# A change to a kernel

A Trainium2 kernel in Tile. Each change is traced through the code before it is run; then its result is given, and at the end why.

## The inputs

From the reference program:

~~~python
D_MODEL = 1024
BATCH = 1
SEQ = 256
DEPTH = 2
GRID_W = 64
Q_BLOCK = 128
HEAD_DIM = 64
ROPE_THETA = 10000.0
EPS = 1e-6
NEG_INF = -1e30
A_HEADS = 8
A_KV_HEADS = 2
B_HEADS = 8
B_BRANCHES = ((128, 1), (512, 4), (2048, 16))
NUM_BUCKETS = 32
REL_MAX_DISTANCE = 1024
C_HEADS = 16
C_Q_RANK = 256
C_KV_RANK = 128
C_NOPE_DIM = 64
C_ROPE_DIM = 32
C_V_DIM = 64
D_FF = 4 * D_MODEL
A_Q_W = A_HEADS * HEAD_DIM
A_KV_W = A_KV_HEADS * HEAD_DIM
B_W = B_HEADS * HEAD_DIM
AB_IN_W = A_Q_W + 2 * A_KV_W + 3 * B_W
AB_OUT_IN = A_Q_W + B_W
C_DOWN_W = C_Q_RANK + C_KV_RANK + C_ROPE_DIM
C_QK_DIM = C_NOPE_DIM + C_ROPE_DIM
C_OUT_IN = C_HEADS * C_V_DIM
N_EVEN = (DEPTH + 1) // 2
N_ODD = DEPTH // 2
N_EVEN_2 = (DEPTH + 1) // 2
N_ODD_2 = DEPTH // 2
MIX_WIDTH = D_MODEL
HALF = MIX_WIDTH // 2
ML_HEADS = 4
ML_HD = HALF // ML_HEADS
ML_CHUNK = 64
FOX_HEADS = 8
FOX_HD = HALF // FOX_HEADS
FOX_QBLOCK = 128
SSM_HEADDIM = 64
SSM_HEADS = HALF // SSM_HEADDIM
SSM_GROUPS = 2
SSM_CONV = 4
def setup_inputs(seed=0):
    out = dict(first_inputs(seed))
    for name, value in second_inputs(seed + 1).items():
        if name != "x":
            out[name + "_2"] = value
    return out
def setup_inputs(seed=0):
    import zlib
    import numpy as np
    out = dict(_drawn_inputs(seed))
    spreads = {}
    factors = {'norm_mix_g': 7.033,
     'a_q_norm_g': 8.0,
     'a_k_norm_g': 8.0,
     'c_q_norm_g': 8.0,
     'c_kv_norm_g': 8.0,
     'ev_ml_norm_2': 8.0,
     'od_conv_b_2': 8.0,
     'od_d_skip_2': 8.0,
     'od_ssm_norm_2': 8.0,
     'od_pool_b_2': 8.0,
     'od_pool_scale_2': 3.003,
     'ffn_conv_b_2': 6.512}
    for name, (base, spread) in spreads.items():
        noise = np.random.default_rng([zlib.crc32(name.encode()), seed]).standard_normal(out[name].shape)
        drawn = base * np.exp(spread * noise) if base else spread * noise
        out[name] = __import__('jax').numpy.asarray(drawn.astype(out[name].dtype))
    for name, factor in factors.items():
        out[name] = (out[name] * factor).astype(out[name].dtype)
    return out
~~~

## The kernel

This version passes the check below. Parts that the changes do not touch are left out, as marked.

~~~python
import math
from contextlib import ExitStack
import numpy as np
import concourse.bass as bass
import concourse.tile as tile
from concourse import mybir
from concourse._compat import with_exitstack
F32 = mybir.dt.float32
F32R = mybir.dt.float32r
AF = mybir.ActivationFunctionType
ALU = mybir.AluOpType
AX = mybir.AxisListType
P = 128
S = 256
D = 1024
KT = D // P
# ... lines 17 to 19 left out
RAWS = 3
# ... lines 21 to 25 left out
    return np.concatenate([np.arange(a, b) for a, b in spans])
def _mla_q_cols(pair):
    out = []
    for h in (2 * pair, 2 * pair + 1):
# ... lines 30 to 33 left out
        rope = [x1, x2, x2, x1]
        out += [nope, *rope] if h % 2 == 0 else [*rope, nope]
    return np.concatenate(out)
def weight_plan():
    plan = []
    def xs(name, idx, cols, kts=range(KT), nk=4):
# ... lines 40 to 56 left out
    def ffn(idx):
        cc = lambda t: _cols((128 * t, 128 * t + 128), (N_FF2 + 128 * t, N_FF2 + 128 * t + 128))
        xs("ffn_w_up_2", idx, np.concatenate([cc(0), cc(1)]))
        for i in range(1, 11):
            ws("ffn_w_up_2", idx, cc(2 * i))
            ws("ffn_w_up_2", idx, cc(2 * i + 1))
            if i >= 2:
                down("ffn_w_down_2", idx, [2 * (i - 2), 2 * (i - 2) + 1])
        for d in (9, 10):
            down("ffn_w_down_2", idx, [2 * d, 2 * d + 1])
# ... lines 67 to 96 left out
    xs("od_w_in_2", 0, np.arange(1544, 2056))
    down("od_w_out_2", 0, [4, 5, 6, 7, 0, 1, 2, 3])
    ffn(1)
    return plan
def lay_weights(inputs):
    parts, sizes = [], []
    src = {}
    def block(name, idx, kts, cols):
        key = (name, idx)
        if key not in src:
            w = np.asarray(inputs[name])[idx]
            src[key] = w.reshape(w.shape[0] // P, P, w.shape[1])
        w = src[key]
# ... lines 110 to 115 left out
    for name, idx, kts, cols in weight_plan():
        if "|" in name:
# ... lines 118 to 120 left out
            b = np.concatenate([block("c_w_uq", 0, [0, 1], qc), block("c_w_ukv", 0, [0], kn)], axis=1)
# ... lines 122 to 124 left out
        sizes.append(b.shape[1])
    return np.concatenate(parts), sizes
def shape_tables():
    f = np.float32
    t = {}
    def angles(pos, dim):
        inv = f(10000.0) ** (-np.arange(0, dim, 2, dtype=f) / f(dim))
        return pos.astype(f)[:, None] * inv[None, :].astype(f)
    def tok(a):
        return a.reshape(2, P, -1).transpose(1, 0, 2).reshape(P, -1).astype(f)
    row, col = np.repeat(np.arange(4), 64), np.tile(np.arange(64), 4)
    ang = np.concatenate([angles(row, 32), angles(col, 32)], axis=-1)
    c, s = np.cos(ang).astype(f), np.sin(ang).astype(f)
    t["rope_ax"] = np.concatenate([tok(np.concatenate([c, c], 1)), tok(np.concatenate([-s, s], 1))], axis=1)
    ang = angles(np.arange(S), 32)
    c, s = np.cos(ang).astype(f), np.sin(ang).astype(f)
    t["rope_k"] = np.concatenate([tok(np.concatenate([c, c], 1)), tok(np.concatenate([-s, s], 1))], axis=1)
    sc = f(96.0 ** -0.5)
    rope = np.concatenate([c.T, c.T, -s.T, s.T], 0) * sc
    ones = np.full((64, S), sc, f)
    t["rope_q"] = np.concatenate([np.concatenate([ones, rope], 0), np.concatenate([rope, ones], 0)], axis=1).astype(f)
    off = np.arange(-255, 256)
    n = np.abs(off)
    nf = np.maximum(n, 1).astype(f)
# ... lines 149 to 161 stand in the diff
    t["mask_s"] = np.concatenate([np.where(i[:, None] <= i[None, :], 0, NEG).astype(f), z], 1)
    pw = np.zeros((4, S, S), f)
    tt = np.arange(S)
    for g, w in enumerate((2, 4, 8, 16)):
        for a in range(S):
            lo = max(a + 1 - w, 0)
# ... lines 168 to 171 left out
    t["ident"] = np.eye(P, dtype=f)
    return {k: np.ascontiguousarray(v, dtype=f) for k, v in t.items()}
class Kern:
    def __init__(self, ctx, tc, a, sizes, stop=None):
# ... lines 176 to 178 left out
        self.wraw = pool("wraw", RAWS)
# ... lines 180 to 182 left out
        self.scrp = pool("scr", 1)
        self.gb = pool("gb", 2)
        self.tn = pool("tn", 24)
        psum = bass.MemoryType.PSUM
# ... lines 187 to 189 left out
        self.dram = pool("dram", 1, space=bass.MemoryType.DRAM)
        self.bg, self.bgcost, self.marks, self.deferred = [], 0.0, set(), []
        self.sizes = sizes
        self.off = np.concatenate([[0], np.cumsum([P * n for n in sizes])]).tolist()
        self.raw, self.w = {}, {}
        self.n_dma = self.n_split = self.n_free = 0
        self.freed = set()
        self.blocks = {}
        for i, (name, idx, *_) in enumerate(weight_plan()):
# ... lines 199 to 202 left out
    def ps(self, shape, kind="s"):
        pool = {"acc": self.p_acc, "s": self.p_s, "o": self.p_o}[kind]
        return pool.tile(shape, F32, tag=kind, name=kind)
    def scr(self, shape):
        return self.scrp.tile(shape, F32, tag="s4", name="s4", bufs=3)
    def scr2(self, shape):
        return self.scrp.tile(shape, F32, tag="s2", name="s2", bufs=5)
    def tiny(self, n):
        return self.tn.tile([P, n], F32, tag="tiny", name="tiny")
# ... lines 212 to 219 stand in the diff
                out=t[:, :n], in_=self.a["weights"][self.off[i]:self.off[i + 1]].rearrange("(p n) -> p n", p=P)
            )
            self.raw[i] = t
            self.n_dma += 1
    def split_step(self):
        i = self.n_split
        n = self.sizes[i]
# ... lines 227 to 231 left out
        raw = self.raw[i]
        a, b = self.part, min(self.part + SUB, n)
        self.nc.scalar.activation(out=hi[:, a:b], in_=raw[:, a:b], func=AF.Copy)
        self.nc.vector.tensor_tensor(out=lo[:, a:b], in0=raw[:, a:b], in1=hi[:, a:b].bitcast(F32), op=ALU.subtract)
        self.part = b
        if b == n:
            del self.raw[i]
            self.part = 0
            self.n_split += 1
            self.dmas()
    def can_split(self):
        return self.n_split < min(self.n_free + RING, len(self.sizes))
    def piece(self, name, nk):
        i = self.blocks[name].pop(0)
        while self.n_split <= i:
            assert self.can_split(), (name, i, self.n_free)
            self.split_step()
        n = self.sizes[i]
# ... lines 250 to 252 left out
    def free(self, *pieces):
        self.freed |= {p[0] for p in pieces}
        while self.n_free in self.freed:
            self.n_free += 1
    def tick(self, ns):
# ... lines 258 to 263 left out
        while self.bgcost > 0 and self.bg:
# ... lines 265 to 277 left out
    def later(self, ns):
        for e in self.deferred:
            e[0] -= ns
        while self.deferred and self.deferred[0][0] <= 0:
            self.deferred.pop(0)[1]()
    def defer(self, ns, fn):
        self.deferred.append([ns, fn])
    def flush(self):
        while self.deferred:
            self.deferred.pop(0)[1]()
    def wait(self, mark):
        while mark not in self.marks:
            yield None
    def need(self, *marks):
        for mark in marks:
            while mark not in self.marks:
# ... lines 294 to 297 left out
    def mm(self, out, lhsT, rhs, start=True, stop=True):
        self.nc.tensor.matmul(out, lhsT=lhsT, rhs=rhs, start=start, stop=stop)
    def tr(self, out, in_):
        self.nc.tensor.transpose(out, in_, self.ident)
    def mm3x(self, out, xh, xl, wh, wl, start, stop):
        self.mm(out, xh, wh, start, False)
        self.mm(out, xh, wl, False, False)
        self.mm(out, xl, wh, False, stop)
    def mm3w(self, out, xh, xl, wh, wl, start, stop):
        self.mm(out, wh, xh, start, False)
        self.mm(out, wh, xl, False, False)
        self.mm(out, wl, xh, False, stop)
    def split_from(self, hi, lo, src):
        self.nc.scalar.activation(out=hi, in_=src, func=AF.Copy)
        self.nc.vector.tensor_tensor(out=lo, in0=src, in1=hi.bitcast(F32), op=ALU.subtract)
    def xt_tile(self):
        t = self.xp.tile([P, 2, KT, S], F32R, tag="xt", name="xt")
        return t
    def unit_x(self, w, xt, ncols, npieces, post, mid=None, kind="acc"):
# ... lines 317 to 324 stand in the diff
                    pieces.append(self.piece(w, nk))
# ... lines 326 to 331 stand in the diff
                if h == 1:
                    self.free(pieces[j])
            post(h, acc)
    def unit_w(self, w, xt, post, kind="acc", nkt=KT):
        pc = self.piece(w, nkt)
        _, wh, wl = pc
        acc = self.ps([P, 2, S], kind)
        for j in range(2):
            for kt in range(nkt):
                self.mm3w(acc[:, j], xt[:, 0, kt], xt[:, 1, kt], wh[:, kt, j * P:j * P + P],
                          wl[:, kt, j * P:j * P + P], kt == 0, kt == nkt - 1)
                self.tick(3 * 109)
        self.free(pc)
        post(acc)
    def down_piece(self, acc, pc, x, h, start, stop, cs=(0, 1)):
        _, wh, wl = pc
# ... lines 348 to 354 left out
    def down_last(self, acc, pcs, xs, post, mid, start=False):
        n = len(pcs)
        for h in range(2):
            for c in range(2):
                for i in range(n):
                    if h == 1 and c == 1 and i == n - 1:
                        mid()
                    self.down_piece(acc, pcs[i], xs[i], h, start and i == 0, i == n - 1, (c,))
                post(h, c, acc[h][c])
# ... lines 364 to 383 stand in the diff
        return g
    def rms_part(self, h, g, dst):
        nc, res = self.nc, self.res
        ss = self.tiny(2)
        junk = self.scr2([P, 512])
        for c in range(2):
            nc.scalar.activation(out=junk, in_=res[:, h, c * 512:c * 512 + 512], func=AF.Square,
                                 accum_out=ss[:, c:c + 1])
        tot = self.tiny(1)
        nc.vector.tensor_tensor(out=tot, in0=ss[:, 0:1], in1=ss[:, 1:2], op=ALU.add)
        rs = self.rstd(tot, 1.0 / D, 0)
        for c in range(2):
            sl = slice(c * 512, c * 512 + 512)
            nc.vector.scalar_tensor_tensor(out=dst[:, sl], in0=res[:, h, sl], scalar=rs, in1=g[:, sl],
                                           op0=ALU.mult, op1=ALU.mult)
    def ln_part(self, h, g, b, st):
        nc, res = self.nc, self.res
        mv = self.tiny(2)
        nc.vector.bn_aggr(out=mv, in_=st)
        rs = self.rstd(mv[:, 1:2], 1.0, 1)
        for c in range(2):
            sl = slice(c * 512, c * 512 + 512)
            nc.vector.scalar_tensor_tensor(out=res[:, h, sl], in0=res[:, h, sl], scalar=mv[:, 0:1], in1=g[:, sl],
                                           op0=ALU.subtract, op1=ALU.mult)
            nc.vector.scalar_tensor_tensor(out=res[:, h, sl], in0=res[:, h, sl], scalar=rs, in1=b[:, sl],
                                           op0=ALU.mult, op1=ALU.add)
    def tr_half(self, src, xt, h, cs=(0, 1)):
        for c in cs:
            p = self.ps([P, 4, P])
            for k in range(4):
                kt = 4 * c + k
# ... lines 415 to 424 stand in the diff
            nu = 22
        else:
            nu = 16
        def up_mlp(u, p):
            r = self.lay.tile([P, 512], F32, tag="r", name="r", bufs=2)
            q = self.lay.tile([P, 512], F32, tag="q", name="q", bufs=2)
# ... lines 431 to 450 left out
        up = up_ffn if gated else up_mlp
        slot = (lambda u: u // 2) if gated else (lambda u: u)
# ... lines 453 to 459 left out
        self.unit_x(up_w, xt, 512, 2, post0, part_b, kind="s")
        for j in range(2):
            p = self.ps([P, 2, S])
# ... lines 463 to 467 left out
        for h in range(2):
            for c in range(2):
                acc[h][c] = self.ps([P, 512], "acc")
        def xof(d):
            return lambda k: (hT[:, d % 4, 0, k], hT[:, d % 4, 1, k])
        nd = nu // 2 if gated else nu
        last = []
        d = 0
        step = 2 if gated else 1
# ... lines 477 to 490 left out
    def exp_rows(self, p, src, nb, hh, n, scale=1.0):
# ... lines 492 to 496 left out
    def attend(self, npairs, prep, logits, v, out, name, add=None, causal=False):
# ... lines 498 to 500 left out
        def stage_s(i, h):
            n = P if causal and h == 0 else S
            ps = self.ps([P, 2, S])
            logits(i, h, ps)
            yield 2 * 4 * n / 2.4
            pr = self.scr2([P, 2, S])
            pm[i, h] = pr
            if add is None:
                nb = self.tiny(2)
                nc.vector.tensor_reduce(out=nb, in_=ps, axis=AX.X, op=ALU.max, negate=True)
                for j in range(2):
                    self.exp_rows(pr[:, j], ps[:, j], nb[:, j:j + 1], j, n)
            else:
                for j in range(2):
                    nb = self.tiny(1)
                    nc.vector.tensor_tensor_reduce(out=pr[:, j, :n], in0=ps[:, j, :n], in1=add(i, h, j), scale=-1.0,
                                                   scalar=3e38, op0=ALU.add, op1=ALU.min, accum_out=nb)
                    self.exp_rows(pr[:, j, :n], pr[:, j, :n], nb, j, n, scale=-1.0)
        def stage_t(i, h):
            if h == 0:
                pt[i] = self.scr([P, 2, 2, S])
            nk = 1 if causal and h == 0 else 2
            pr = pm.pop((i, h))
            ps = self.ps([P, 2, 2, P])
            for j in range(2):
                for k in range(nk):
                    self.tr(ps[:, j, k], pr[:, j, k * P:k * P + P])
            yield 2 * nk * 109
            dst = pt[i][:, :, 0:nk, h * P:h * P + P]
            if h == 0:
                nc.scalar.activation(out=dst, in_=ps[:, :, 0:nk], func=AF.Copy)
            else:
                nc.vector.tensor_copy(out=dst, in_=ps[:, :, 0:nk])
        def stage_o(i):
            t = pt.pop(i)
            o = self.ps([P, S], "o")
            if causal:
                for j in range(2):
                    self.mm(o, v(i, j, 0), t[:, j, 0], j == 0, False)
                for j in range(2):
                    self.mm(o[:, P:], v(i, j, 1), t[:, j, 1, P:], False, j == 1)
                yield 6 * 216
            else:
                for j in range(2):
                    for k in range(2):
                        self.mm(o, v(i, j, k), t[:, j, k], j + k == 0, j + k == 2)
                yield 4 * 432
# ... lines 548 to 587 stand in the diff
            nc.vector.scalar_tensor_tensor(out=self.res[:, h, sl], in0=self.res[:, h, sl], scalar=ALPHA, in1=acc,
# ... lines 589 to 595 stand in the diff
            if not last:
                box["xt"] = self.xt_tile()
# ... lines 598 to 606 stand in the diff
            self.need(*needs(order[d]))
            pc = self.piece(w, 2)
            for h in range(2):
# ... lines 610 to 615 stand in the diff
    def finish(self, stage):
        if self.stop == stage:
            for h in range(2):
                self.nc.sync.dma_start(out=self.a["out"][h * P:h * P + P, :], in_=self.res[:, h])
            return True
        return False
    def run(self):
        nc, a = self.nc, self.a
# ... lines 624 to 635 stand in the diff
        if self.finish("mix0"):
# ... lines 637 to 704 stand in the diff
                nc.gpsimd.tensor_tensor(out=tab[:, i, s], in0=rope[:, s],
                                        in1=gq[:, i, s].unsqueeze(1).to_broadcast([P, 2, 64]), op=ALU.mult)
        qaT = L([P, 4, S], "qT", bufs=2)
        kaT = L([P, 2, 2, S], "kaT")
        va = L([P, 2, 2, 192], "va")
# ... lines 710 to 730 stand in the diff
            return t1, rs, t2
        def post_q(h, acc):
            t1, rs, t2 = normed_rope(acc.rearrange("p (n d) -> p n d", d=64), 0, h, 8, 0.125)
            nc.vector.tensor_tensor(out=t2, in0=t1, in1=rs.unsqueeze(2).to_broadcast([P, 8, 64]), op=ALU.mult)
            def go():
                p = self.ps([P, 4, P])
# ... lines 737 to 740 left out
            self.defer(4000, go)
        def post_kv(h, acc):
            t1, rs, t2 = normed_rope(acc[:, :128].rearrange("p (n d) -> p n d", d=64), 1, h, 2, 1.0)
            kk = self.scr2([P, 2, 256])
            kv = kk.rearrange("p g (e d) -> p g e d", d=64)
            nc.gpsimd.memset(kv[:, :, 1:3], 0.0)
            for e in (0, 3):
                nc.vector.tensor_tensor(out=kv[:, :, e], in0=t1, in1=rs.unsqueeze(2).to_broadcast([P, 2, 64]), op=ALU.mult)
# ... lines 749 to 751 left out
            def go():
                p = self.ps([P, 2, 2, P])
# ... lines 754 to 756 left out
                nc.vector.tensor_copy(out=kaT[:, :, :, h * P:h * P + P], in_=p)
                if h == 1:
                    self.marks.add("ka")
            if h == 0:
                self.defer(2000, go)
# ... lines 762 to 767 stand in the diff
        out_b = lambda i: (oT[:, 0, 4 + i], oT[:, 1, 4 + i])
        def gqa():
            yield from self.wait("ka")
            def logits(i, h, p):
                for j in range(2):
                    self.mm(p[:, j], qaT[:, i, h * P:h * P + P], kaT[:, i // 2, j])
# ... lines 774 to 797 stand in the diff
            self.unit_w(("ab_w_in", 0), xt, lambda p, i=i: nc.scalar.activation(out=qbT[:, 2 * i:2 * i + 2], in_=p, func=AF.Copy, scale=0.125))
        def post_k(p, i):
            nc.scalar.activation(out=kbT[0:64, 2 * i:2 * i + 2, 0], in_=p[0:64], func=AF.Copy)
            nc.vector.tensor_copy(out=kbT[64:128, 2 * i:2 * i + 2, 1], in_=p[64:128])
        for i in range(2):
            self.unit_w(("ab_w_in", 0), xt, lambda p, i=i: post_k(p, i))
        def post_v(h, acc):
            vv = vb[:, h].rearrange("p g (e d) -> p g e d", d=64)
            nc.scalar.activation(out=vv[:, :, 0:3:2], in_=acc.rearrange("p (g e d) -> p g e d", g=4, e=2), func=AF.Copy)
            if h == 1:
                self.marks.add("vb")
# ... lines 809 to 812 left out
    def layer1(self, xt, part_b):
        nc, a, lay = self.nc, self.a, self.lay
        L = lambda shape, name, **k: lay.tile(shape, F32, tag=name, name=name, **k)
# ... lines 816 to 828 left out
        def post(h, acc):
            ss = self.tiny(2)
            junk = self.scr2([P, 256])
            nc.scalar.activation(out=junk, in_=acc[:, 0:256], func=AF.Square, accum_out=ss[:, 0:1])
            rs0 = self.rstd(ss[:, 0:1], 1.0 / 256, 0)
            nc.scalar.activation(out=junk[:, :P], in_=acc[:, 256:384], func=AF.Square, accum_out=ss[:, 1:2])
            rs1 = self.rstd(ss[:, 1:2], 1.0 / 128, 0)
            t = cn[h] = self.scr2([P, 512])
# ... lines 837 to 845 left out
            bc = lambda x: x.unsqueeze(1).to_broadcast([P, 4, 32])
            nc.vector.tensor_tensor(out=t[:, 384:512].rearrange("p (r d) -> p r d", d=32), in0=bc(t1), in1=bc(t2), op=ALU.add)
        def transposed(h):
            p = self.ps([P, 4, P])
# ... lines 850 to 854 left out
        def values(h, pc):
            _, wh, wl = pc
            t = slice(h * P, h * P + P)
            for c in range(2):
                acc = self.ps([P, 512], "acc")
# ... lines 860 to 864 left out
        self.unit_x(("c_w_down", 0), xt, 416, 2, post, part_b)
# ... lines 866 to 874 left out
        oT = self.xt_tile()
        qT = {}
        wq = {}
        def prep(i):
            if i % 2 == 0:
                wq[i // 2] = self.piece(("c_w_uq|c_w_ukv", 0), 1)
            _, wh, wl = wq[i // 2]
            wh, wl = wh[:, 0], wl[:, 0]
            pq, pk = self.ps([P, 2, S]), self.ps([P, S])
# ... lines 884 to 898 left out
        def logits(i, h, p):
            for j in range(2):
                self.mm(p[:, j], qT[i][:, j, h * P:h * P + P], kT[:, i % 2, j])
        self.bg.append(self.attend(8, prep, logits, lambda i, j, k: v[:, k, i, 64 * j:64 * j + P],
                                   lambda i: (oT[:, 0, i], oT[:, 1, i]), "c"))
        self.ratio = 3.0
        return self.project(("c_w_out", 0), oT, [0, 1, 2, 3], lambda d: [("c", 2 * d), ("c", 2 * d + 1)], self.close_rms("norm_mlp_g", D))
    def log1p_exp(self, shape, x, name):
# ... lines 907 to 923 stand in the diff
        L = lambda shape, name, **k: lay.tile(shape, F32, tag=name, name=name, **k)
        def rows(*src):
            t = self.gb.tile([P, D], F32, tag="g", name="g")
            for i, (nm, off, n) in enumerate(src):
                self.bcast(t[:, i * 512:i * 512 + n], nm, off, n)
# ... lines 929 to 940 left out
        b_mv, b_mo = rows(("ev_b_in_2", 1024, D))
# ... lines 942 to 945 left out
        self.unit_x(("ev_w_in_2", 0), xt, 512, 2, post_mv, part_b)
        gr = L([P, 2, 16], "gr")
        gtok = self.scr2([P, 2, 2, P])
        nc.gpsimd.memset(gtok, 0.0)
        gT = self.scr2([P, 2, S])
        gs = L([P, 3, S], "gs")
        gk = L([P, 2, 3, 12], "gk")
        def post_g(h, acc):
            nc.vector.tensor_tensor(out=gr[:, h], in0=acc[:, :16], in1=b16, op=ALU.add)
            if h:
                q = self.log1p_exp([P, 2, 12], gr[:, :, 4:16], "g")
                nc.vector.scalar_tensor_tensor(out=gtok[:, :, 1, 0:12], in0=gr[:, :, 4:16], scalar=0.0, in1=q,
                                               op0=ALU.min, op1=ALU.subtract)
                nc.vector.tensor_copy(out=gtok[:, :, 0, 0:4], in_=gr[:, :, 0:4])
                self.defer(5000, gates1)
        def gates1():
            p = self.ps([P, 2, S])
# ... lines 963 to 966 left out
            one = self.scr2([P, S])
# ... lines 968 to 970 left out
            nc.vector.tensor_tensor(out=g, in0=gT[:, 0], in1=f, op=ALU.subtract)
# ... lines 972 to 974 left out
            self.defer(3500, gates2)
# ... lines 976 to 998 left out
        hml = self.scr([P, 2, 512])
        gate = self.scr([P, 2, 512])
        st = L([P, 8, 6], "st")
        oT = self.xt_tile()
        def mlstm():
            yield from self.wait("mqk")
            yield from self.wait("gates")
            wt = {}
            def one(n):
                p = self.ps([P, 384])
                self.mm(p[:, 0:256], qk[:, n, 0:P], qk[:, 4 + n])
                self.mm(p[:, 256:384], qk[:, n, P:], qk[:, 4 + n, P:])
                m = self.ps([P, S])
                self.mm(m, self.ident[:, n:n + 1].to_broadcast([P, P]), gs[:, 2])
                yield 1080
                w = self.scr2([P, 384])
# ... lines 1015 to 1021 left out
            def two(n):
                w = wt.pop(n)
                o = self.ps([P, 2, 130], "o")
                self.mm(o[:, 0, 0:129], w[:, 0:P], mv[:, 0, n, 0:129])
                self.mm(o[:, 1, 0:129], w[:, P:256], mv[:, 0, n, 0:129], True, False)
                self.mm(o[:, 1, 0:129], w[:, 256:384], mv[:, 1, n, 0:129], False, True)
                yield 660
                d = self.tiny(2)
# ... lines 1030 to 1033 left out
                nc.vector.tensor_tensor(out=dst, in0=o[:, :, 0:P], in1=d.unsqueeze(2).to_broadcast([P, 2, P]), op=ALU.mult)
                for h in range(2):
                    nc.vector.bn_stats(out=st[:, 4 * h + n], in_=hml[:, h, n * P:n * P + P])
            for n in range(5):
                if n < 4:
                    yield from one(n)
                if n:
                    yield from two(n - 1)
# ... lines 1042 to 1050 stand in the diff
                    dst = hml[:, h, n * P:n * P + P]
                    m = 4 * h + n
                    nc.vector.tensor_scalar(out=dst, in0=dst, scalar1=mvar[:, m, 0:1], scalar2=rs[:, m:m + 1],
                                            op0=ALU.subtract, op1=ALU.mult)
                nc.vector.tensor_tensor(out=hml[:, h], in0=hml[:, h], in1=gate[:, h], op=ALU.mult)
            for x in range(8):
                yield 500
            for h in range(2):
                p = self.ps([P, 4, P])
# ... lines 1060 to 1077 left out
        b_fq, b_fk = rows(("ev_b_in_2", 2056, D))
        fT = [None, L([P, 8, S], "t8b")]
        def post_fkq(kq, b):
            def post(h, acc):
                t = self.scr([P, 8, 66])
# ... lines 1083 to 1088 left out
                def go():
                    for c in range(2):
                        p = self.ps([P, 4, P])
# ... lines 1092 to 1097 left out
                self.defer(1000, go)
            return post
# ... lines 1100 to 1112 left out
        def fox():
            yield from self.wait("fv")
            yield from self.wait("fqk")
# ... lines 1116 to 1126 left out
    def layer3(self, xt, part_b):
        nc, a, lay = self.nc, self.a, self.lay
        L = lambda shape, name, **k: lay.tile(shape, F32, tag=name, name=name, **k)
# ... lines 1130 to 1217 left out
        y = self.scr([P, 2, 512])
        gm = L([P, 2, 384], "gm")
        oT = self.xt_tile()
        sn = L([P, 512], "sn")
        self.bcast(sn, "od_ssm_norm_2", 0, 512)
        def ssd():
            yield from self.wait("dt")
            for g in range(2):
                p = self.ps([P, 384])
                self.mm(p[:, 0:256], bT[:, g, 0:P], cT[:, g])
                self.mm(p[:, 256:384], bT[:, g, P:], cT[:, g, P:])
# ... lines 1229 to 1231 left out
            def one(n):
                m = self.ps([P, S])
                self.mm(m, self.ident[:, n:n + 1].to_broadcast([P, P]), acs)
                yield 432
                w = wt[n] = self.scr2([P, 384])
# ... lines 1237 to 1243 left out
            yield from self.wait("x")
            o = None
            for n in range(9):
                if n < 8:
                    yield from one(n)
# ... lines 1249 to 1252 left out
                if m % 4 == 0:
                    o = self.ps([P, 2, 256], "o")
                sl, so = slice(64 * m, 64 * m + 64), slice(64 * (m % 4), 64 * (m % 4) + 64)
                self.mm(o[:, 0, so], w[:, 0:P], xd[:, 0, sl])
                self.mm(o[:, 1, so], w[:, P:256], xd[:, 0, sl], True, False)
                self.mm(o[:, 1, so], w[:, 256:384], xd[:, 1, sl], False, True)
                yield 640
                if m % 4 == 3:
                    g = m // 4
                    sg = slice(256 * g, 256 * g + 256)
                    for h in range(2):
                        v4 = lambda t: t[:, h, sg].rearrange("p (n d) -> p n d", d=64)
                        nc.gpsimd.tensor_tensor(out=v4(x), in0=v4(x),
# ... lines 1266 to 1277 stand in the diff
                yield 600
            for h in range(2):
                p = self.ps([P, 4, P])
                for k in range(4):
                    self.tr(p[:, k], y[:, h, k * P:k * P + P])
                t = slice(h * P, h * P + P)
# ... lines 1284 to 1294 left out
        u = self.scr([P, 2, 512])
# ... lines 1296 to 1298 left out
        def pools():
            for i in range(2):
                p = self.ps([P, 2, S])
                for j in range(2):
                    g = 2 * i + j
                    self.mm(p[:, j], u[:, 0, g * P:g * P + P], pw0[:, g], True, False)
                    self.mm(p[:, j, P:], u[:, 1, g * P:g * P + P], pw1[:, g], False, True)
                yield 1300
                t = self.scr2([P, 2, S])
                nc.scalar.activation(out=t, in_=p, func=AF.Copy)
                for _ in range(2):
                    yield 500
                q = self.ps([P, 2, S])
                for j in range(2):
                    self.mm(q[:, j], pw[:, 2 * i + j], t[:, j])
                yield 860
                for j in range(2):
                    g = 2 * i + j
                    r = self.scr2([P, S])
# ... lines 1318 to 1326 left out
def tile_two_blocks(ctx: ExitStack, tc: tile.TileContext, a, sizes, stop=None):
    k = Kern(ctx, tc, a, sizes, stop)
# ... lines 1329 to 1333 left out
def kernel(**inputs):
# ... lines 1335 to 1346 left out
    w, sizes = lay_weights(inp)
# ... lines 1348 to 1368 left out
~~~

## The check

Each version is built for the chip and then run in the instruction-level simulator with its race detector on. The run must end, and the outputs must be finite and agree with the reference within bounds. A version can fail by a data race, a semaphore race, a deadlock, NaN or inf, wrong values, a read of memory that it has not written, or a refusal by the build. The simulator fills memory that was never written with NaN and refuses most reads of bytes that still belong to an earlier tile. Tile gives a tile its slot at its first write; tiles of one tag take their slots in the order in which the code first writes them, while other ready work may be reordered; a deadlock over slots is found when the kernel is built.

## Change 1, to the kernel above

~~~diff
--- before.py
+++ after.py
@@ -149,13 +149,13 @@
     large = 8 + (np.log(nf / f(8)) / f(math.log(128.0)) * f(8)).astype(np.int32)
     large = np.minimum(large, 15)
     bucket = np.where(off > 0, 16, 0) + np.where(n < 8, n, large)
-    oh = np.zeros((P, 512), f)
+    oh = np.zeros((32, 512), f)
     oh[bucket, np.arange(511)] = 1.0
     t["onehot"] = oh
     cnt = (n <= 64).astype(int) + (off % 4 == 0) + (off % 16 == 0)
     lnc = np.full(512, NEG, f)
     lnc[:511] = np.where(cnt > 0, np.log(np.maximum(cnt, 1)), NEG)
-    t["lncount"] = np.broadcast_to(lnc, (P, 512)).astype(f)
+    t["lncount"] = np.broadcast_to(lnc, (8, 512)).astype(f)
     i = np.arange(P)
     z = np.zeros((P, P), f)
     t["mask_q"] = np.concatenate([z, np.where(i[None, :] <= i[:, None], 0, NEG).astype(f)], 1)
@@ -212,8 +212,8 @@
     def bcast(self, out, name, off, n):
         src = self.a[name]
         self.nc.sync.dma_start(out=out, in_=bass.AP(tensor=src.tensor, offset=src.offset + off, ap=[[0, P], [1, n]]))
-    def dmas(self):
-        while self.n_dma < min(self.n_split + RAWS, len(self.sizes)):
+    def dmas(self, ahead=RAWS):
+        while self.n_dma < min(self.n_split + ahead, len(self.sizes)):
             i, n = self.n_dma, self.sizes[self.n_dma]
             t = self.wraw.tile([P, PIECE], F32, tag="raw", name="raw")
             self.nc.sync.dma_start(
@@ -317,8 +317,6 @@
         nk = KT // npieces
         pieces = []
         for h in range(2):
-            if h == 1 and mid:
-                mid()
             acc = self.ps([P, 512], kind)
             for j in range(npieces):
                 if h == 0:
@@ -326,6 +324,8 @@
                 _, wh, wl = pieces[j]
                 for k in range(nk):
                     kt = j * nk + k
+                    if mid and h == 0 and kt == KT - 2:
+                        mid()
                     self.mm3x(acc[:, :ncols], xt[:, 0, kt, h * P:h * P + P], xt[:, 1, kt, h * P:h * P + P],
                               wh[:, k], wl[:, k], kt == 0, kt == KT - 1)
                     self.tick(3 * max(ncols, 256) / 2.4)
@@ -364,20 +364,11 @@
         self.free(*pcs)
     def rstd(self, ss, scale, eps):
         nc = self.nc
-        sd, rs = self.tiny(1), self.tiny(1)
+        n = ss.shape[-1]
+        sd, rs = self.tiny(n), self.tiny(n)
         nc.scalar.activation(out=sd, in_=ss, func=AF.Sqrt, scale=scale, bias=self.eps[:, eps:eps + 1])
         nc.vector.reciprocal(out=rs, in_=sd)
         return rs
-    def rstd_dve(self, out, x, n):
-        nc = self.nc
-        I32 = mybir.dt.int32
-        y, u = out, self.tiny(n)
-        nc.vector.tensor_scalar(out=y.bitcast(I32), in0=x.bitcast(I32), scalar1=-0.5, scalar2=float(0x5F3759DF),
-                                op0=ALU.mult, op1=ALU.add)
-        for i in range(4):
-            nc.vector.tensor_tensor(out=u, in0=y, in1=y, op=ALU.mult)
-            nc.vector.scalar_tensor_tensor(out=u, in0=u, scalar=0.5, in1=x, op0=ALU.mult, op1=ALU.mult)
-            nc.vector.scalar_tensor_tensor(out=y, in0=u, scalar=1.5, in1=y, op0=ALU.subtract, op1=ALU.mult)
     def gain(self, name, off):
         g = self.gb.tile([P, D], F32, tag="g", name="g")
         self.bcast(g, name, off, D)
@@ -415,10 +406,11 @@
                 self.tr(p[:, k], src[:, kt * P:kt * P + P])
             t = slice(h * P, h * P + P)
             self.split_from(xt[:, 0, 4 * c:4 * c + 4, t], xt[:, 1, 4 * c:4 * c + 4, t], p)
-    def ffn(self, xt, part_b, gated, layer, post, mid):
+    def ffn(self, xt, part_b, gated, layer, load, post, mid):
         up_w, down_w = [((n + "_2") if gated else n, layer) for n in (("ffn_w_up", "ffn_w_down") if gated else ("mlp_w1", "mlp_w2"))]
         nc = self.nc
         hT = self.xp.tile([P, 4, 2, 2, S], F32R, tag="xt", name="hT")
+        load()
         if gated:
             cw = self.lay.tile([P, 22, 2, 4], F32, tag="cw", name="cw")
             nc.sync.dma_start(out=cw, in_=self.a["ffn_conv"][layer].rearrange("p (t g f) -> p t g f", t=22, g=2))
@@ -548,40 +540,42 @@
             hi, lo = out(i)
             self.split_from(hi, lo, o)
             self.marks.add((name, i))
-        for i in range(npairs + 1):
+        for i in range(npairs + 2):
             if i < npairs:
                 yield from prep(i)
                 yield from stage_s(i, 0)
-            if i:
-                yield from stage_t(i - 1, 1)
+            if 1 <= i <= npairs:
+                yield from stage_t(i - 1, 0)
+            if i >= 2:
+                yield from stage_o(i - 2)
             if i < npairs:
                 yield from stage_s(i, 1)
-            if i:
-                yield from stage_o(i - 1)
-            if i < npairs:
-                yield from stage_t(i, 0)
+            if 1 <= i <= npairs:
+                yield from stage_t(i - 1, 1)
     def close_rms(self, name, off, in_place=False):
         nc = self.nc
-        g = self.gain(name, off)
         src = [None, None]
         box = {}
+        def load():
+            box["g"] = self.gain(name, off)
         def post(h, c, acc):
             sl = slice(c * 512, c * 512 + 512)
             nc.vector.tensor_tensor(out=self.res[:, h, sl], in0=acc, in1=self.res[:, h, sl], op=ALU.add)
             if c == 1:
                 src[h] = self.res[:, h] if in_place else self.scr([P, D])
-                self.rms_part(h, g, src[h])
+                self.rms_part(h, box["g"], src[h])
         def mid():
             box["xt"] = self.xt_tile()
             self.tr_half(src[0], box["xt"], 0)
         def part_b():
             self.tr_half(src[1], box["xt"], 1)
-        return post, mid, part_b, box
+        return load, post, mid, part_b, box
     def close_ln(self, which, layer, last=False):
         nc = self.nc
-        g = self.gain(f"{which}_g_2", layer * D)
-        b = self.gain(f"{which}_b_2", layer * D)
         box = {}
+        def load():
+            box["g"] = self.gain(f"{which}_g_2", layer * D)
+            box["b"] = self.gain(f"{which}_b_2", layer * D)
         st = [self.tiny(12), self.tiny(12)]
         def post(h, c, acc):
             sl = slice(c * 512, c * 512 + 512)
@@ -589,7 +583,7 @@
                                            op0=ALU.mult, op1=ALU.add)
             nc.vector.bn_stats(out=st[h][:, 6 * c:6 * c + 6], in_=self.res[:, h, sl])
             if c == 1:
-                self.ln_part(h, g, b, st[h])
+                self.ln_part(h, box["g"], box["b"], st[h])
                 if last:
                     nc.sync.dma_start(out=self.a["out"][h * P:h * P + P, :], in_=self.res[:, h])
         def mid():
@@ -598,9 +592,9 @@
                 self.tr_half(self.res[:, 0], box["xt"], 0)
         def part_b():
             self.tr_half(self.res[:, 1], box["xt"], 1)
-        return post, mid, part_b, box
+        return load, post, mid, part_b, box
     def project(self, w, oT, order, needs, close):
-        post, mid, part_b, box = close
+        load, post, mid, part_b, box = close
         acc = [[self.ps([P, 512], "acc") for _ in range(2)] for _ in range(2)]
         x = lambda d: (lambda k: (oT[:, 0, order[d] * 2 + k], oT[:, 1, order[d] * 2 + k]))
         for d in range(2):
@@ -610,6 +604,7 @@
                 self.down_piece(acc, pc, x(d), h, d == 0, False)
             self.free(pc)
         self.need(*needs(order[2]), *needs(order[3]))
+        load()
         pcs = [self.piece(w, 2), self.piece(w, 2)]
         self.down_last(acc, pcs, [x(2), x(3)], post, mid)
         return part_b, box
@@ -624,12 +619,14 @@
         self.res = self.big.tile([P, 2, D], F32, name="res")
         self.ident = self.const.tile([P, P], F32, name="ident")
         self.eps = self.const.tile([P, 2], F32, name="eps")
-        for h in range(2):
-            nc.sync.dma_start(out=self.res[:, h], in_=a["x"][h * P:h * P + P, :])
-        nc.sync.dma_start(out=self.ident, in_=a["ident"])
         nc.vector.memset(self.eps[:, 0:1], 1e-6)
         nc.vector.memset(self.eps[:, 1:2], 1e-5)
+        nc.scalar.preload_act_table(AF.Sqrt)
+        nc.sync.dma_start(out=self.res[:, 0], in_=a["x"][0:P, :])
         g0 = self.gain("norm_mix_g", 0)
+        nc.sync.dma_start(out=self.ident, in_=a["ident"])
+        self.dmas(1)
+        nc.sync.dma_start(out=self.res[:, 1], in_=a["x"][P:S, :])
         self.dmas()
         with self.tc.tile_pool(name="l0", bufs=1) as self.lay:
             part_b, box = self.layer0(g0)
@@ -637,68 +634,65 @@
             return
         close = self.close_rms("norm_mix_g", D)
         with self.tc.tile_pool(name="f0", bufs=1) as self.lay:
-            self.ffn(box["xt"], part_b, False, 0, close[0], close[1])
+            self.ffn(box["xt"], part_b, False, 0, *close[:3])
         if self.finish("mlp0"):
             return
-        part_b, box = close[2:]
+        part_b, box = close[3:]
         with self.tc.tile_pool(name="l1", bufs=1) as self.lay:
             part_b, box = self.layer1(box["xt"], part_b)
         if self.finish("mix1"):
             return
         close = self.close_rms("final_norm_g", 0, in_place=True)
         with self.tc.tile_pool(name="f1", bufs=1) as self.lay:
-            self.ffn(box["xt"], part_b, False, 1, close[0], close[1])
+            self.ffn(box["xt"], part_b, False, 1, *close[:3])
         if self.finish("first"):
             return
-        part_b, box = close[2:]
+        part_b, box = close[3:]
         with self.tc.tile_pool(name="l2", bufs=1) as self.lay:
             part_b, box = self.layer2(box["xt"], part_b)
         if self.finish("mix2"):
             return
         close = self.close_ln("ln2", 0)
         with self.tc.tile_pool(name="f2", bufs=1) as self.lay:
-            self.ffn(box["xt"], part_b, True, 0, close[0], close[1])
+            self.ffn(box["xt"], part_b, True, 0, *close[:3])
         if self.finish("ffn0"):
             return
-        part_b, box = close[2:]
+        part_b, box = close[3:]
         with self.tc.tile_pool(name="l3", bufs=1) as self.lay:
             part_b, box = self.layer3(box["xt"], part_b)
         if self.finish("mix3"):
             return
         close = self.close_ln("ln2", 1, last=True)
         with self.tc.tile_pool(name="f3", bufs=1) as self.lay:
-            self.ffn(box["xt"], part_b, True, 1, close[0], close[1])
+            self.ffn(box["xt"], part_b, True, 1, *close[:3])
     def layer0(self, g0):
         nc, a, lay = self.nc, self.a, self.lay
         L = lambda shape, name, **k: lay.tile(shape, F32, tag=name, name=name, **k)
-        rb = L([32, 8], "rb")
-        oh = self.scr2([P, 512])
-        lnc = self.scr2([P, 512])
-        nc.sync.dma_start(out=rb, in_=a["rel_bias"])
-        nc.sync.dma_start(out=oh, in_=a["onehot"])
-        nc.sync.dma_start(out=lnc, in_=a["lncount"])
-        rope = self.scr2([P, 2, 2, 64])
+        xt = self.xt_tile()
+        xs = [self.scr([P, D]) for _ in range(2)]
+        for h in range(2):
+            self.rms_part(h, g0, xs[h])
+        self.tr_half(xs[0], xt, 0)
+        rope, gq = self.scr2([P, 2, 2, 64]), self.scr2([P, 2, 2, 64])
         nc.sync.dma_start(out=rope, in_=a["rope_ax"].rearrange("p (s h d) -> p s h d", s=2, h=2))
-        gq = self.scr2([P, 2, 2, 64])
         for i, nm in enumerate(("a_q_norm_g", "a_k_norm_g")):
             self.bcast(gq[:, i, 0], nm, 0, 64)
             self.bcast(gq[:, i, 1, 0:32], nm, 32, 32)
             self.bcast(gq[:, i, 1, 32:64], nm, 0, 32)
-        xt = self.xt_tile()
-        xs = [self.scr([P, D]) for _ in range(2)]
-        for h in range(2):
-            self.rms_part(h, g0, xs[h])
-            if h == 0:
-                bp = self.ps([8, 512])
-                self.mm(bp, rb, oh[:32])
-                f8 = self.scr2([8, 512])
-                nc.vector.tensor_tensor(out=f8, in0=bp, in1=lnc[:8], op=ALU.add)
-                self.tr_half(xs[0], xt, 0)
+        rb, tmp = L([32, 8], "rb"), L([32, 3, 512], "vb")
+        oh, lnc, f8 = tmp[:, 0], tmp[:8, 1], tmp[:8, 2]
+        nc.sync.dma_start(out=rb, in_=a["rel_bias"])
+        nc.sync.dma_start(out=oh, in_=a["onehot"])
+        nc.sync.dma_start(out=lnc, in_=a["lncount"])
         fd = self.dram.tile([8, 512], F32, name="fd")
         gd = self.dram.tile([8, P * 512], F32, name="gd")
-        nc.sync.dma_start(out=fd, in_=f8)
-        fda = fd[:, :]
-        nc.sync.dma_start(out=gd[:, :].rearrange("h (p j) -> h p j", p=P), in_=fda.unsqueeze(1).to_broadcast([8, P, 512]))
+        def biases():
+            p = self.ps([8, 512])
+            self.mm(p, rb, oh)
+            nc.vector.tensor_tensor(out=f8, in0=p, in1=lnc, op=ALU.add)
+            nc.sync.dma_start(out=fd, in_=f8)
+            nc.sync.dma_start(out=gd[:, :].rearrange("h (p j) -> h p j", p=P),
+                              in_=fd[:, :].unsqueeze(1).to_broadcast([8, P, 512]))
         tab = L([P, 2, 2, 2, 64], "tab")
         for i in range(2):
             for s in range(2):
@@ -710,21 +704,19 @@
         nc.gpsimd.memset(va, 0.0)
         qbT = L([P, 4, S], "qT", bufs=2)
         kbT = L([P, 4, 2, S], "kbT")
-        vb = L([P, 2, 4, 192], "vb")
         nc.gpsimd.memset(kbT, 0.0)
-        nc.gpsimd.memset(vb, 0.0)
         oT = self.xt_tile()
+        self.defer(3000, biases)
         def normed_rope(src, i, h, n, scale):
             sq, t1, t2 = (self.scr2([P, n, 64]) for _ in range(3))
-            ss, rs = self.tiny(n), self.tiny(n)
+            ss = self.tiny(n)
             nc.scalar.activation(out=sq, in_=src, func=AF.Square)
             bc = lambda x: x.unsqueeze(1).to_broadcast([P, n, x.shape[-1]])
+            nc.vector.tensor_reduce(out=ss, in_=sq, axis=AX.X, op=ALU.add)
+            rs = self.rstd(ss, 1.0 / 64, 0)
             nc.vector.tensor_tensor(out=t1, in0=src, in1=bc(tab[:, i, 0, h]), op=ALU.mult)
             nc.vector.tensor_tensor(out=t2[:, :, 0:32], in0=src[:, :, 32:64], in1=bc(tab[:, i, 1, h, 0:32]), op=ALU.mult)
             nc.vector.tensor_tensor(out=t2[:, :, 32:64], in0=src[:, :, 0:32], in1=bc(tab[:, i, 1, h, 32:64]), op=ALU.mult)
-            nc.vector.tensor_reduce(out=ss, in_=sq, axis=AX.X, op=ALU.add)
-            nc.vector.tensor_scalar(out=ss, in0=ss, scalar1=1.0 / 64, scalar2=1e-6, op0=ALU.mult, op1=ALU.add)
-            self.rstd_dve(rs, ss, n)
             if scale != 1.0:
                 nc.vector.tensor_scalar(out=rs, in0=rs, scalar1=scale, scalar2=None, op0=ALU.mult)
             nc.vector.tensor_tensor(out=t1, in0=t1, in1=t2, op=ALU.add)
@@ -762,6 +754,8 @@
             else:
                 self.defer(3500, go)
         self.unit_x(("ab_w_in", 0), xt, 512, 2, post_q, lambda: self.tr_half(xs[1], xt, 1))
+        vb = L([P, 2, 4, 192], "vb")
+        nc.gpsimd.memset(vb, 0.0)
         self.unit_x(("ab_w_in", 0), xt, 256, 1, post_kv)
         none = lambda i: iter(())
         out_a = lambda i: (oT[:, 0, i], oT[:, 1, i])
@@ -774,24 +768,24 @@
             yield from self.attend(4, none, logits, lambda i, j, k: va[:, k, i // 2, 64 * j:64 * j + P], out_a, "a")
         ft = {}
         def load_f(i):
-            for j in range(2):
-                t = self.scr2([P, 384])
-                g = gd[2 * i + j:2 * i + j + 1, :]
-                nc.sync.dma_start(out=t, in_=bass.AP(tensor=g.tensor, offset=g.offset + 127, ap=[[511, P], [1, 384]]))
-                ft[i, j] = t
+            t = self.scr([P, 2, 384]) if i == 2 else self.gb.tile([P, 2, 384], F32, tag="g", name="ft")
+            g = gd[2 * i:2 * i + 2, :]
+            nc.sync.dma_start(out=t, in_=bass.AP(tensor=g.tensor, offset=g.offset + 127, ap=[[511, P], [P * 512, 2], [1, 384]]))
+            ft[i] = t
         def dil():
             yield from self.wait("vb")
-            load_f(0)
             def prep(i):
-                if i:
-                    load_f(i)
+                if i == 2:
+                    load_f(3)
                 return
                 yield
             def logits(i, h, p):
                 for j in range(2):
                     self.mm(p[:, j], qbT[:, i, h * P:h * P + P], kbT[:, i, j])
-            add = lambda i, h, j: ft[i, j][:, P:P + S] if h == 0 else ft[i, j][:, 0:S]
+            add = lambda i, h, j: ft[i][:, j, P:P + S] if h == 0 else ft[i][:, j, 0:S]
             yield from self.attend(4, prep, logits, lambda i, j, k: vb[:, k, i, 64 * j:64 * j + P], out_b, "b", add=add)
+        for i in range(3):
+            load_f(i)
         self.bg += [gqa(), dil()]
         self.ratio = 0.8
         for i in range(2):
@@ -907,17 +901,19 @@
         nc = self.nc
         T = lambda n: self.lay.tile(shape, F32, tag=name + n, name=name + n)
         e, z, z2, q = T("e"), T("z"), T("z2"), T("q")
+        gp = nc.gpsimd
         nc.scalar.activation(out=e, in_=x, func=AF.Abs)
         nc.scalar.activation(out=e, in_=e, func=AF.Exp, scale=-1.0)
         nc.vector.tensor_scalar(out=z, in0=e, scalar1=2.0, scalar2=None, op0=ALU.add)
         nc.vector.reciprocal(out=z, in_=z)
-        nc.vector.tensor_tensor(out=z, in0=z, in1=e, op=ALU.mult)
-        nc.vector.tensor_tensor(out=z2, in0=z, in1=z, op=ALU.mult)
-        nc.vector.tensor_scalar(out=q, in0=z2, scalar1=1.0 / 17, scalar2=None, op0=ALU.mult)
-        for n in (15, 13, 11, 9, 7, 5, 3):
-            nc.vector.scalar_tensor_tensor(out=q, in0=q, scalar=1.0 / n, in1=z2, op0=ALU.add, op1=ALU.mult)
-        nc.vector.scalar_tensor_tensor(out=q, in0=q, scalar=1.0, in1=z, op0=ALU.add, op1=ALU.mult)
-        nc.vector.tensor_scalar(out=q, in0=q, scalar1=2.0, scalar2=None, op0=ALU.mult)
+        gp.tensor_tensor(out=z, in0=z, in1=e, op=ALU.mult)
+        gp.tensor_tensor(out=z2, in0=z, in1=z, op=ALU.mult)
+        gp.tensor_scalar(out=q, in0=z2, scalar1=1.0 / 17, scalar2=1.0 / 15, op0=ALU.mult, op1=ALU.add)
+        for n in (13, 11, 9, 7, 5, 3, 1):
+            gp.tensor_tensor(out=q, in0=q, in1=z2, op=ALU.mult)
+            gp.tensor_scalar(out=q, in0=q, scalar1=1.0 / n, scalar2=None, op0=ALU.add)
+        gp.tensor_tensor(out=q, in0=q, in1=z, op=ALU.mult)
+        gp.tensor_scalar(out=q, in0=q, scalar1=2.0, scalar2=None, op0=ALU.mult)
         return q
     def layer2(self, xt, part_b):
         nc, a, lay = self.nc, self.a, self.lay
@@ -1042,9 +1038,7 @@
             mvar = L([P, 8, 2], "mvar")
             for n in range(8):
                 nc.vector.bn_aggr(out=mvar[:, n], in_=st[:, n])
-            var, rs = self.tiny(8), self.tiny(8)
-            nc.vector.tensor_scalar(out=var, in0=mvar[:, :, 1], scalar1=1e-5, scalar2=None, op0=ALU.add)
-            self.rstd_dve(rs, var, 8)
+            rs = self.rstd(mvar[:, :, 1], 1.0, 1)
             yield from self.wait("mo")
             for h in range(2):
                 for n in range(4):
@@ -1266,12 +1260,11 @@
                                                 in1=b8[:, 2, 4 * g:4 * g + 4].unsqueeze(2).to_broadcast([P, 4, 64]), op=ALU.mult)
                         nc.vector.tensor_tensor(out=y[:, h, sg], in0=o[:, h], in1=x[:, h, sg], op=ALU.add)
                         nc.vector.tensor_tensor(out=y[:, h, sg], in0=y[:, h, sg], in1=zs[:, h, sg], op=ALU.mult)
-            ss, rs = self.tiny(2), self.tiny(2)
+            ss = self.tiny(2)
             for h in range(2):
                 junk = self.scr2([P, 512])
                 nc.scalar.activation(out=junk, in_=y[:, h], func=AF.Square, accum_out=ss[:, h:h + 1])
-            nc.vector.tensor_scalar(out=ss, in0=ss, scalar1=1.0 / 512, scalar2=1e-5, op0=ALU.mult, op1=ALU.add)
-            self.rstd_dve(rs, ss, 2)
+            rs = self.rstd(ss, 1.0 / 512, 1)
             for h in range(2):
                 nc.vector.scalar_tensor_tensor(out=y[:, h], in0=y[:, h], scalar=rs[:, h:h + 1], in1=sn, op0=ALU.mult, op1=ALU.mult)
             for _ in range(8):
~~~

### Trace

1. Hunks in order.
   - Tables: `onehot` [32,512] and `lncount` [8,512], both previously 128 rows.
   - `dmas(ahead)`: tag "raw".
   - `unit_x`: `mid` moves into the h=0 pass at kt == 6, while `acc` is open; PSUM tag "s".
   - `rstd` takes width n; `rstd_dve` is deleted.
   - `ffn`, `close_*`, `project`: the gain loads move into `load()`; tag "g" (2 slots).
   - `attend`: one more pipeline stage; tags "s4" (3), "s2" (5), "o".
   - `run`: DMA order and `preload_act_table`.
   - `layer0`: bias table is built in a deferred `biases`, with staging `tmp` under tag "vb"; `ft` becomes [P,2,384] in "g" or "s4".
   - `log1p_exp`: moves to GpSimd.
   - Norms in layers 0, 2 and 3 use `rstd`.

2. Tables. `bucket` is at most 16 + 15 = 31, so 32 rows hold every index. `oh = tmp[:, 0]` is [32,512] and `lnc = tmp[:8, 1]` is [8,512], so the DMA shapes agree. The product `mm(p, rb, oh)` contracts 32 partitions and gives [8,512] fp32, which is exactly one 2 KiB bank. The add reads p from PSUM and `lnc` from SBUF; the Trainium skill's page on PSUM allows VectorE one PSUM tensor input. Legal.

3. Does `vb` take the slot of `tmp` while `tmp` is needed? `L([32, 3, 512], "vb")` takes 6144 bytes per partition; [P,2,4,192] also takes 6144. `biases` is deferred by 3000 before the first `unit_x`. That unit ticks 3*512/2.4 = 640 per step, so the fifth tick passes 3000; the body of `tick` is left out, but the same queue carries the transposes of q and k that must be traced there. It is first in the FIFO. Its matmul, add and `dma_start(out=fd, in_=f8)` are therefore traced before `vb = L(...)` and the memset that follows the unit. The memset waits for the release of `tmp`, whose last reader is the fd DMA. Nothing in that chain waits on GpSimd's later work: `rb`, `oh` and `lnc` come by DMA, `p` from TensorE. Closed by the placement of the `vb` line after the unit.

4. DRAM order and addresses. fd is written, gd is written from fd, and then `load_f(0..2)` is traced after the second unit; all are on tracked tiles, so the reads follow by dependency. The new pattern starts at 2i*65536 + 127, with steps 511, 65536 and 1. Last element within a row: 127 + 511*127 + 383 = 65407, below 65536. For i = 3, rows 6 and 7 are used, inside 8. `ft[i][:, j, P:P+S]` ends at 384. In bounds.

5. Slots of "g". First writes: g0, ft0, ft1, ft3, then the gain from `load()`. g0 is released after the second `rms_part`. ft3 is loaded in `prep(2)`; ft0's readers are the two stage_s calls of pair 0, traced in trip 0. Can the gain and ft3 block each other? Two slots serve whichever comes next; ft0 and ft1 end with trips 0 and 1 and wait for neither. A cell is 4096 bytes and ft needs 3072. No cycle.

6. Slots of "s4". xs[0], xs[1] and ft2 take three. xs[0] ends at its transposes, xs[1] at `mid`. In `attend`, trip i writes pt[i-1] by stage_t(i-1,0) before stage_o(i-2) drops pt[i-2]: two live, plus ft2 gives three. What if fewer are free? The copy into pt[1] would wait for pt[0], whose stage_t(0,1) was traced in trip 1 before it, and stage_o(0) needs only that and an "o" bank. It is ready work and may go ahead of the blocked copy, so the release arrives.

7. Pipeline trips with npairs = 4. Trip 0: s(0,0), s(0,1). Trip 1: s(1,0), t(0,0), s(1,1), t(0,1). Trip 2: s(2,0), t(1,0), o(0), s(2,1), t(1,1). Trip 4: t(3,0), o(2), t(3,1). Trip 5: o(3). Each pm and pt entry is made before its pop. Live `pr` tiles peak at three of five "s2" slots. Layer 1's `kT[:, i % 2]` is read by logits(i,0) and (i,1) in trip i, before prep(i+1) and well before prep(i+2). In the causal case t(i,0) writes k = 0 for the first half; o reads `t[:, j, 0]` and `t[:, j, 1, P:]`, both written.

8. `mid` inside the open group. kt = j*nk + k equals 6 exactly once with h == 0. For h = 0 the matmuls read columns 0 to 127 of xt; `mid` writes 128 to 255, first read with h = 1. The transposes use new "s" tiles; the skill's PSUM page says a transpose clears written bits only in its own bank and quadrants, and two live tiles do not share a bank. In `ffn`, `acc` is itself an "s" tile, so two "s" banks are needed; the kernel already holds two at once in `prep` (pq, pk) and `one` (p, m). The open group cannot be damaged.

9. `rstd` widths. `normed_rope` passes [P,n], mLSTM `mvar[:, :, 1]` [P,8], SSM [P,2]; `ss.shape[-1]` gives 8 or 2, 8, 2. Epsilon columns: 0 is 1e-6 for q/k, 1 is 1e-5 for the other two, equal to the removed constants; scales 1/64, 1 and 1/512 match. Both eps columns are memset at the start of `run`. ScalarE reads the strided SBUF view legally. Printed callers of `rstd_dve` are all replaced; other lines are left out because the change does not touch them.

10. `log1p_exp`. Before: q = z2/17, then (q + 1/n)*z2 for 15 to 3, then (q + 1)*z*2. After: z2/17 + 1/15, then q*z2 + 1/n for 13 to 1, then *z*2. Same polynomial. All GpSimd operands are SBUF tiles; the activation alone reads x. Between consecutive GpSimd steps partitions match, and Tile adds the waits.

11. `run` and `load`. res[:, 0], g0, ident, one weight piece, res[:, 1]: each is written before its reader. `dmas(1)` then `dmas()` loads pieces 0, then 1 and 2. `close[:3]` is load, post, mid in ffn's order and `close[3:]` is part_b, box. `load()` precedes every `post`, so `box["g"]` exists. The page set shows no entry for `preload_act_table`; nothing printed speaks against it, and it touches no tile.

12. Weighing. No step yielded a fault. The riskiest new access is the reuse of the "vb" slot: the memset of `vb` over `tmp` while f8 goes out to fd. It closes because `biases` is traced within the first `unit_x`, ahead of the `vb` line, and the release of `tmp` covers the DMA. The s4 pressure is next and resolves by ready work. The forecast is a pass, with residual doubt on the unseen `tick` and the preload call.

Verdict before the run: it passes the check (chance of passing: 83 in 100).

### Result

The version passed the check.

## Why change 1 passed

A near version deadlocked:

~~~text
DeadlockException: Deadlock detected!
Tile raw_108 (needed by I-109, InstDMACopy from kernel.py::219) is waiting for a slot of tag 'raw' (without tag= or offset=, a tile's tag is its name) of pool 'wraw' (bufs=3); all of that tag's slots are held by raw_102, raw_104, raw_106.
If the tiles on a line above must be live at the same time, raise bufs= for their tag or give some of them another tag.
  line 1358, in kernel: with _tile.TileContext(nc) as tc:
~~~

From that version to this one:

~~~diff
--- before.py
+++ after.py
@@ -213,6 +213,6 @@
         src = self.a[name]
         self.nc.sync.dma_start(out=out, in_=bass.AP(tensor=src.tensor, offset=src.offset + off, ap=[[0, P], [1, n]]))
-    def dmas(self, n=RAWS):
-        while self.n_dma < min(self.n_split + n, len(self.sizes)):
+    def dmas(self, ahead=RAWS):
+        while self.n_dma < min(self.n_split + ahead, len(self.sizes)):
             i, n = self.n_dma, self.sizes[self.n_dma]
             t = self.wraw.tile([P, PIECE], F32, tag="raw", name="raw")
~~~

The easiest break was the new argument of `dmas`. The body assigns `i, n = self.n_dma, self.sizes[self.n_dma]` while the `while` test reads the lookahead again on every trip. This version names the lookahead `ahead`, so `min(self.n_split + ahead, len(self.sizes))` keeps its meaning: `self.dmas(1)` traces piece 0, the later `self.dmas()` pieces 1 and 2. A fourth waits until `split_step` has traced a piece's last reads and done `self.n_split += 1`. With `bufs=3`, each new raw tile then follows the readers that free a slot.

The near version called the parameter `n`. After the first trip the bound was `n_split` plus a piece width, so one call ran on through later pieces with no split traced between them. The message fits the first four raw tiles: `raw_108` waits while `raw_102`, `raw_104` and `raw_106` hold all slots.

Likely, since the message does not name it, the closing link is the load of `res[:, 1]`. It is traced after `self.dmas(1)` on the same `nc.sync` queue, so it may be held behind `raw_108`, while the second `rms_part`, traced before the splits, needs it. A cautious rule follows: do not queue a tag's tile beyond its slots ahead of work that its holders' release depends on. That build stopped, so nothing reached a chip.

The trace in hindsight. The forecast was right. Step 11 has the deciding count, "loads pieces 0, then 1 and 2", and it recounts correctly with `RAWS = 3`. It did not ask whether `n`, reassigned inside the loop, could change the bound, so the risk that the near version shows was passed over rather than closed. Step 3 rested partly on the left-out body of `tick`, and step 6 on the scheduler letting ready work go ahead. The pass settles for the simulator the doubts about the "vb" slot, the "s4" slots and `preload_act_table`; a chip run is not run.

To carry over. When a loop limit becomes a parameter, check that the loop body does not assign the same name, and count how many tiles of the tag one call can trace before any of their releasing reads.
